# A change to a kernel

A Trainium2 kernel in raw Bass. Each change is traced through the code before it is run; then its result is given, and at the end why.

## The inputs

From the reference program:

~~~python
D_MODEL = 1024
BATCH = 1
SEQ = 256
DEPTH = 1
DEC_BATCH = 8
DEC_SEQ = 8
PAST_LEN = 2048
PAGE_SIZE = 128
MIX_WIDTH = D_MODEL
MOBA_HEADS = 8
MOBA_HEAD_DIM = 64
D_MOBA = MOBA_HEADS * MOBA_HEAD_DIM
MOBA_BLOCK = 256
MOBA_TOPK = 3
Q_BLOCK = 32
ROPE_THETA = 500000.0
ROPE_DIMS = MOBA_HEAD_DIM // 4
GLA_HEADS = 4
GLA_DK = 64
GLA_DV = 128
D_GLA_K = GLA_HEADS * GLA_DK
D_GLA = GLA_HEADS * GLA_DV
GLA_GATE_RANK = 16
GLA_GATE_NORM = 16.0
GLA_CHUNK = 64
D_FF = 2816
N_SUBLAYERS = 3
ALPHA = (2.0 * DEPTH) ** 0.25
BETA = (8.0 * DEPTH) ** -0.25
LN_EPS = 1e-5
RMS_EPS = 1e-6
MIX_COLS = (D_MOBA, D_MOBA, D_MOBA, D_GLA_K, D_GLA_K, D_GLA, D_GLA, GLA_GATE_RANK)
MIX_SPLITS = tuple(int(s) for s in np.cumsum(MIX_COLS)[:-1])
D_MIX_IN = int(sum(MIX_COLS))
kernel_name = 'hybrid_moba_gla_macaron_step'
_drawn_inputs = setup_inputs
def setup_inputs(seed: int = 0) -> dict:
    key = jax.random.key(seed)
    ks = jax.random.split(key, 21)
    n_pages = PAST_LEN // PAGE_SIZE
    n_phys = (DEC_BATCH * n_pages * 5) // 4
    def nrm(k, shape, scale):
        return jax.random.normal(k, shape, jnp.float32) * scale
    page_table = jax.random.permutation(ks[5], n_phys)[:DEC_BATCH * n_pages]
    page_table = page_table.reshape(DEC_BATCH, n_pages).astype(jnp.int32)
    return {
        'x_prompt': nrm(ks[0], (BATCH, SEQ, D_MODEL), 1.0),
        'x_sample': nrm(ks[1], (DEC_BATCH, DEC_SEQ, D_MODEL), 1.0),
        'cache_k': nrm(ks[2], (DEPTH, n_phys, PAGE_SIZE, MOBA_HEADS, MOBA_HEAD_DIM), 1.0),
        'cache_v': nrm(ks[3], (DEPTH, n_phys, PAGE_SIZE, MOBA_HEADS, MOBA_HEAD_DIM), 1.0),
        'state_gla': nrm(ks[4], (DEPTH, DEC_BATCH, GLA_HEADS, GLA_DK, GLA_DV), 1.0),
        'page_table': page_table,
        'c_prompt': nrm(ks[6], (BATCH, D_MODEL), 1.0),
        'c_sample': nrm(ks[7], (DEC_BATCH, D_MODEL), 1.0),
        'w_ada': nrm(ks[8], (DEPTH, D_MODEL, 3 * N_SUBLAYERS * D_MODEL), 0.5 * D_MODEL ** -0.5),
        'b_ada': nrm(ks[9], (DEPTH, 3 * N_SUBLAYERS * D_MODEL), 0.01),
        'ln_g': 1.0 + nrm(ks[10], (DEPTH, N_SUBLAYERS, D_MODEL), 0.01),
        'ln_b': nrm(ks[11], (DEPTH, N_SUBLAYERS, D_MODEL), 0.01),
        'w_ffn1_in': nrm(ks[12], (DEPTH, D_MODEL, 2 * D_FF), D_MODEL ** -0.5),
        'w_ffn1_out': nrm(ks[13], (DEPTH, D_FF, D_MODEL), BETA * D_FF ** -0.5),
        'w_mix_in': nrm(ks[14], (DEPTH, D_MODEL, D_MIX_IN), D_MODEL ** -0.5),
        'w_gk_up': nrm(ks[15], (DEPTH, GLA_GATE_RANK, D_GLA_K), GLA_GATE_RANK ** -0.5),
        'b_gk': nrm(ks[16], (DEPTH, D_GLA_K), 0.1),
        'gla_norm_g': 1.0 + nrm(ks[17], (DEPTH, GLA_DV), 0.01),
        'w_mix_out': nrm(ks[18], (DEPTH, MIX_WIDTH, D_MODEL), BETA * MIX_WIDTH ** -0.5),
        'w_ffn2_in': nrm(ks[19], (DEPTH, D_MODEL, 2 * D_FF), D_MODEL ** -0.5),
        'w_ffn2_out': nrm(ks[20], (DEPTH, D_FF, D_MODEL), BETA * D_FF ** -0.5),
    }
def setup_inputs(seed=0):
    import zlib
    import numpy as np
    out = dict(_drawn_inputs(seed))
    spreads = {}
    factors = {'ln_g': 3.106, 'gla_norm_g': 200.0, 'cache_v': 15.89, 'ln_b': 5.512, 'cache_k': 4.979}
    for name, (base, spread) in spreads.items():
        noise = np.random.default_rng([zlib.crc32(name.encode()), seed]).standard_normal(out[name].shape)
        drawn = base * np.exp(spread * noise) if base else spread * noise
        out[name] = __import__('jax').numpy.asarray(drawn.astype(out[name].dtype))
    for name, factor in factors.items():
        out[name] = (out[name] * factor).astype(out[name].dtype)
    return out
~~~

## The kernel

This version passes the check below. Parts that the changes do not touch are left out, as marked.

~~~python
from contextlib import ExitStack
import numpy as np
import concourse.bass as bass
from concourse import mybir
F32 = mybir.dt.float32
F32R = mybir.dt.float32r
I32 = mybir.dt.int32
ALU = mybir.AluOpType
ACT = mybir.ActivationFunctionType
X_AXIS = mybir.AxisListType.X
P = 128
D = 1024
KT = D // P
S = 256
NB, T = 8, 8
NS = NB * T
N = S + NS
TILES = [(0, P), (P, P), (S, NS)]
FF = 2816
FC = FF // P
H, HD = 8, 64
HP = H // 2
# ... lines 23 to 37 left out
STORED_MIX = 6
WORK = 9088
NPAIR = NB // 2
RING = 16
GROUPS = RING // 4
QR = H * T
CQ, CK, CV, CQG, CKG, CVG, CGG = 0, 4, 8, 12, 14, 16, 20
NCH = 24
SLOT = 2048
# ... lines 47 to 52 stand in the diff
        return 32
    return 32 * sum(1 for m in range(n % R, n + 1, R) if not MO <= m < MO + 2)
def is_ada(n):
    return n < F1 or (F1 <= n < O1 and (n - F1) % 2 == 1) or A2 <= n < MI
ADA_AT = {n: m for m, n in enumerate([n for n in range(END) if is_ada(n)])}
PAIR_AT = [0, 2, 1, 3] + list(range(4, 18))
WSLOTS = [n for n in range(END) if not is_ada(n)]
WPOS = {n: i for i, n in enumerate(WSLOTS)}
PARTS = [0 if is_ada(n) else 1 for n in range(END)]
def wbuf(n):
    return WPOS[n] % 2
# ... lines 64 to 69 left out
def mix_fills(k):
    fills = []
    if 3 <= k <= 6:
        fills += [("po", k - 3)]
# ... lines 74 to 94 left out
PAGE_GROUPS = [("k", 0, j, bi) for j in range(4) for bi in range(2)]
# ... lines 96 to 112 left out
for _i in range(NPAIR):
    _m = 5 * _i + 3
    if _i + 1 < NPAIR:
        PAGE_GROUPS += [("k", _i + 1, j, bi) for j in range(2) for bi in range(2)]
# ... lines 117 to 119 left out
    PAGE_GROUPS += [("v", _i, g, 0) for g in range(4)]
    if _i + 1 < NPAIR:
        PAGE_GROUPS += [("k", _i + 1, 2, bi) for bi in range(2)]
    PAGE_GROUPS += [("v", _i, g, 1) for g in range(4)]
    FILLS += [("p", _i, q) for q in range(5)]
    if _i + 1 < NPAIR:
        PAGE_GROUPS += [("k", _i + 1, 3, bi) for bi in range(2)]
# ... lines 127 to 130 left out
GROUP_AT = {key: n for n, key in enumerate(PAGE_GROUPS)}
# ... lines 132 to 135 left out
def place_groups():
    queue, last, buf, before = [(MI + x) % R for x in range(R)] + [IN_H], {}, [], []
    for n in range(len(PAGE_GROUPS)):
# ... lines 139 to 153 left out
        _, i, j, bi, p = key
# ... lines 155 to 168 left out
def shape_constants():
    p = np.arange(P)
    parts = {}
    parts["ident"] = np.eye(P)
    parts["comb"] = (np.arange(NC)[None] == p[:, None] % 32).astype(float)
    parts["mean"] = np.full((P, P), 1.0 / D)
    parts["gmean"] = np.full((P, P), 1.0 / GV)
    parts["eps"] = np.full((P, 1), LN_EPS)
# ... lines 177 to 183 left out
    parts["rot"] = rot
# ... lines 185 to 192 left out
    parts["cos"], parts["sin"] = cos, sin
# ... lines 194 to 196 left out
    parts["causal"] = np.concatenate([c1, c2], 1)
# ... lines 198 to 203 left out
    parts["own"] = own.reshape(P, -1)
    f = np.arange(4 * HD)[None]
    parts["diag"] = ((f // P == bi_[:, None]) & (f // HD % 2 == hh_[:, None])).astype(float)
    f = np.arange(HP * 2 * T)[None]
    parts["sel"] = ((f // 16 == c_[:, None]) & (f // 8 % 2 == bi_[:, None]) & (f % 8 == t_[:, None])).astype(float)
    tie = (np.arange(NBLK)[None, :] < np.arange(NBLK)[:, None]).astype(float)
    parts["tie"] = np.broadcast_to(tie.reshape(1, -1), (P, NBLK * NBLK))
    reset = np.ones((P, N))
    reset[:, [0] + [S + T * b for b in range(NB)]] = 0.0
    parts["reset"] = reset
# ... lines 214 to 217 left out
    parts["gmask"] = np.stack(masks, 1).reshape(P, -1).astype(float)
    parts["bmask"] = (np.arange(NB)[None] == q // T).astype(float)
    at, out = {}, []
    w = 0
    for name, a in parts.items():
# ... lines 223 to 226 left out
CAT, CTAB = shape_constants()
# ... lines 228 to 235 left out
def layer_kernel(nc, a, o):
    ctx = ExitStack()
    with ctx:
# ... lines 239 to 243 left out
        def C(name, rows=P):
            lo, hi = CAT[name]
            return cst[0:rows, lo:hi]
        with ExitStack() as weights:
            raw = sb("raw", [P, R, SLOT], F32, weights)
            wh = sb("wh", [P, 2, SLOT], F32R, weights)
            wl = sb("wl", [P, 2, SLOT], F32R, weights)
        ring = sb("ring", [P, RING, 512])
        kT = sb("kT", [P, 2, HP, 512])
        prob = sb("prob", [P, PAST])
        PT = sb("PT", [P, NPAGE, P])
        X = sb("X", [P, KT, N])
        Z = sb("Z", [P, KT, N])
# ... lines 257 to 259 left out
        Hh = sb("Hh", [P, KT, N], F32R)
        Hl = sb("Hl", [P, KT, N], F32R)
# ... lines 262 to 276 left out
        Qz = sb("Qz", [P, NB, HP, 32])
        knew = sb("knew", [P, HP, NS])
        vnew = sb("vnew", [P, H * HD])
        with ExitStack() as ffn:
            Gh = sb("Gh", [P, FC, N], F32R, ffn)
            Gl = sb("Gl", [P, FC, N], F32R, ffn)
        with ExitStack() as ends:
            sq = sb("sq", [P, 2, 2, N], F32, ends)
            xn = sb("xn", [P, 3, D], F32, ends)
            crow = sb("crow", [NC, D], F32, ends)
            csig = sb("csig", [NC, D], F32, ends)
            prow = sb("prow", [NPRM, P], F32, ends)
            scaled = sb("scaled", [P, KT, N], F32, ends)
        with ExitStack() as mixer:
            M = sb("M", [P, NCH, N], F32, mixer)
            W = sb("W", [P, WORK], F32, mixer)
            small = sb("small", [P, 192], F32, mixer)
        B = [ctx.enter_context(nc.psum_tensor(f"B{i}", [P, 512], F32)) for i in range(8)]
        OB = 2
        def split_view(t, n, kind):
            v = t[:, wbuf(n), :]
            if kind == "ffn_in":
                return v.rearrange("p (a k f) -> p a k f", a=2, k=KT)
            if kind == "wide":
                return v.rearrange("p (k f) -> p k f", k=KT)
            if kind == "ffn_out":
                return v[:, 0:11 * P].rearrange("p (k f) -> p k f", k=11)
            raise ValueError(kind)
        def raw_view(n):
            if n == MO:
                return M[:, :, :].rearrange("p c n -> p (c n)")[:, 0:SLOT]
            return W[:, 0:SLOT] if n == MO + 1 else raw[:, n % R, :]
        def landing(n):
            return landed_mo[n - MO] if MO <= n < MO + 2 else landed[n % R]
        def page_at(b, j):
            if b == IN_H:
                half = (pages_h, pages_l)[j // 2][:, HP:KT, :].rearrange("p c n -> p (c n)")
# ... lines 314 to 358 left out
        used = sem("used")
# ... lines 360 to 365 left out
        out_read = sem("out_read")
# ... lines 367 to 379 left out
        go_sq, go_r, go_o, go_hi, go_done = sem("go_sq"), sem("go_r"), sem("go_o"), sem("go_hi"), sem("go_done")
# ... lines 381 to 401 left out
        class At:
            def __init__(self, n0=0, i=0, step=0):
                self.n0, self.i = n0 + i * step, None
            def __call__(self, f, off=0):
                return f(self.n0 + off)
# ... lines 407 to 410 left out
        def _(sp):
# ... lines 412 to 415 left out
            mix_out = a["w_mix_out"].rearrange("(k p) f -> p k f", p=P)
            def wait_used(n):
                kind, i, g, bi = PAGE_GROUPS[n]
# ... lines 419 to 422 left out
            def wait_free(t):
                n = t.n0
                if n == MO:
                    wait_used(LAST_GROUP[IN_M])
                elif n == MO + 1:
                    wait_used(LAST_GROUP[IN_W])
                elif MO + 2 <= n < F2 + 2:
                    wait_used(LAST_GROUP[n % R])
                elif n >= R and is_ada(n - R):
                    sp.wait_ge(used, n - R + 1)
                elif n >= R:
                    sp.wait_ge(lo_ready, t(split_through, -R))
            def load_wide(t, src, c):
                c = c if isinstance(c, int) else sp.snap(c)
                dst = raw_view(t.n0).rearrange("p (k f) -> p k f", k=KT)
                wait_free(t)
                for ks in (slice(0, 4), slice(4, 8)):
                    sp.dma_start(dst[:, ks, :], src[:, ks, bass.ds(c, 256)]).then_inc(landing(t.n0), 16)
            def load_ada(n):
                turn, half = divmod(ADA_AT[n], 2)
                pair = PAIR_AT[turn]
                dst = raw[:, n % R, :].rearrange("p (k f) -> p k f", k=4)
                wait_free(At(n))
                for x in range(2):
                    sp.dma_start(dst[:, 2 * x:2 * x + 2, :],
                                 ada[:, 4 * half + 2 * x:4 * half + 2 * x + 2, 512 * pair:512 * pair + 512]
                                 ).then_inc(landed[n % R], 16)
            def load_ffn_in(t, src, c):
                c = c if isinstance(c, int) else sp.snap(c)
                dst = raw[:, t.n0 % R, :].rearrange("p (a k f) -> p a k f", a=2, k=KT)
                wait_free(t)
                for h in range(2):
                    sp.dma_start(dst[:, h, :, :], src[:, :, h, bass.ds(c, P)]).then_inc(landed[t.n0 % R], 16)
            def load_ffn_out(t, src, half, c):
                c = c if isinstance(c, int) else sp.snap(c)
                dst = raw[:, t.n0 % R, 0:11 * P].rearrange("p (k f) -> p k f", k=11)
                wait_free(t)
                for lo, hi in ((0, 6), (6, 11)):
                    sp.dma_start(dst[:, lo:hi, :], src[:, 11 * half + lo:11 * half + hi, bass.ds(c, P)]
                                 ).then_inc(landed[t.n0 % R], 16)
            def load_pages(n):
                kind, i, g, bi = PAGE_GROUPS[n]
# ... lines 465 to 470 left out
                if GROUP_BEFORE[n] is not None:
                    wait_used(GROUP_BEFORE[n])
                elif b == IN_H:
                    sp.wait_ge(used, MI + 12)
                elif b == IN_M:
                    sp.wait_ge(tp_filled, FILL_AT[("po", 3)] + 1)
# ... lines 477 to 501 left out
                    sp.dma_start(wgk[:, :], a["w_gk_up"]).then_inc(s_gla, 16)
                    sp.dma_start(pages[:, :], a["page_table"]).then_inc(s_pg, 16)
            for i in range(4):
                for j in range(4):
                    load_ffn_out(At(O1 + j, i, 4), ffn_out[0], j % 2, i * 256 + P * (j // 2))
            for k in range(6):
                load_ada(A2 + k)
            for n in range(12):
# ... lines 510 to 517 stand in the diff
            for i in range(5):
                for j in range(4):
                    load_ffn_in(At(F2 + 2 + j, i, 4), ffn_in[1], i * 512 + P * (2 + j))
            for i in range(4):
                for j in range(4):
                    load_ffn_out(At(O2 + j, i, 4), ffn_out[1], j % 2, i * 256 + P * (j // 2))
            for n, (half, t) in enumerate(Y_GROUPS):
                t0, tn = TILES[t]
                if n in Y_ON_ACT:
# ... lines 527 to 529 left out
                fs = slice(512 * half, 512 * half + 512)
                dst = o["y_prompt"][t0:t0 + tn, fs] if t < 2 else o["y_sample"][:, fs]
                sp.dma_start(dst, xn[0:tn, t, fs]).then_inc(y_stored, 16)
# ... lines 533 to 535 left out
        def _(pe):
            ident = C("ident")
            def wait_high(t):
                pe.wait_ge(hi_ready, t(split_through))
            def wait_low(t):
                pe.wait_ge(lo_ready, t(split_through))
            def product(out, t, high, low, xh, xl, start, stop, low_waited):
# ... lines 543 to 548 left out
                for k, w in enumerate(low):
                    m = pe.matmul(out, w, xh[k], start=False, stop=stop and k == last)
                return m
            def first_slot(t, kind, b0, s):
                vh, vl = split_view(wh, t.n0, kind), split_view(wl, t.n0, kind)
# ... lines 554 to 556 left out
                for h in range(2):
                    for k in range(KT):
# ... lines 559 to 561 left out
                        pe.matmul(B[b0 + h][:, 0:N], part(vh, h, k), Hh[:, k, :], start=(k == 0), stop=False)
                        pe.matmul(B[b0 + h][:, 0:N], part(vh, h, k), Hl[:, k, :], start=False, stop=False)
                wait_low(t)
                for h in range(2):
                    for k in range(KT):
                        m = pe.matmul(B[b0 + h][:, 0:N], part(vl, h, k), Hh[:, k, :], start=False, stop=(k == KT - 1))
                m.then_inc(used, 1)
            def pair_slot(t, kind, b0):
                vh, vl = split_view(wh, t.n0, kind), split_view(wl, t.n0, kind)
                wait_high(t)
                xh, xl = [Hh[:, k, :] for k in range(KT)], [Hl[:, k, :] for k in range(KT)]
                for h in range(2):
                    if kind == "ffn_in":
                        high, low = [vh[:, h, k, :] for k in range(KT)], [vl[:, h, k, :] for k in range(KT)]
                    else:
# ... lines 577 to 582 stand in the diff
                wait_high(t)
                ks = range(11 * half, 11 * half + 11)
                product(B[bank][:, 0:N], t, [vh[:, k, :] for k in range(11)], [vl[:, k, :] for k in range(11)],
                        [Gh[:, k, :] for k in ks], [Gl[:, k, :] for k in ks],
                        half == 0, half == 1, False).then_inc(used, 1)
            def ada_slot(n):
                pair, half = divmod(ADA_AT[n], 2)
                v = raw[:, n % R, :].rearrange("p (k f) -> p k f", k=4)
# ... lines 591 to 596 left out
                m.then_inc(used, 1)
# ... lines 598 to 604 left out
            def hidden_out(base, read):
                for i in range(4):
                    for j in range(4):
                        if j % 2 == 0:
                            pe.wait_ge(out_read, i * 2 + (read + j // 2 - 1))
# ... lines 610 to 629 left out
            def x_tile(k):
                if k == 2:
                    pe.wait_ge(out_read, 1)
# ... lines 633 to 660 left out
            for i in range(11):
                for j in range(2):
                    pe.wait_ge(out_read, i * 2 + (READ["F1"] + j - 1))
                    if i == 0 and j == 0:
                        first_slot(At(F1), "ffn_in", 0, 0)
                    else:
                        pair_slot(At(F1 + 4 * i + 2 * j), "ffn_in", 2 * j)
# ... lines 668 to 672 left out
            hidden_out(O1, READ["O1"])
# ... lines 674 to 683 left out
            pe.wait_ge(out_read, READ["MI"])
            def turn_bank(key):
                n, m = FILL_AT[key], BEFORE[FILL_AT[key]]
                if m is not None:
# ... lines 688 to 694 left out
            def wait_dve(key):
                pe.wait_ge(tp_dve, dve_through(FILL_AT[key]))
# ... lines 697 to 700 left out
            def turn_keys(i, j, bi):
                at = wait_pages(("k", i, j, bi))
                for p in range(4):
                    bank = turn_bank(("k", i, j, bi, p))
                    for c in range(HP):
                        m = pe.transpose(bank[:, c * P:(c + 1) * P], at[p][:, c * P:(c + 1) * P], ident)
                    m.then_inc(tp_filled, 1)
            def scores(i, j):
                if 4 * i + j >= 2:
                    pe.wait_ge(s_act, 4 * i + j - 1)
                for bi in range(2):
                    wait_act(("k", i, j, bi, 3))
                    wait_dve(("k", i, j, bi, 3))
                    for c in range(HP):
# ... lines 715 to 717 left out
            def own_scores(i):
                bank = turn_bank(("own", i))
                for bi in range(2):
                    for c in range(HP):
# ... lines 722 to 724 left out
            def turn_probs(i):
                for q in range(5):
                    bank = turn_bank(("p", i, q))
                    pe.wait_ge(exp_done, 9 * i + min(2 * q + 2, 9))
                    if q < 4:
                        for p in range(4):
                            at = (4 * q + p) * P
                            m = pe.transpose(bank[:, p * P:(p + 1) * P], prob[:, at:at + P], ident)
# ... lines 733 to 741 stand in the diff
                            wait_act(("p", i, g))
                        else:
                            wait_dve(("p", i, g))
                    if i >= 1 and g == 0:
                        pe.wait_ge(om_ready, i)
                    for p in range(4):
                        for c in range(HP):
# ... lines 749 to 754 stand in the diff
                                  vnew[:, c * P:(c + 1) * P], start=False, stop=True)
                m.then_inc(pv_out, 1)
            def pick_heads(i):
                bank = turn_bank(("pick", i))
                pe.wait_ge(om_ready, i + 1)
                for bi in range(2):
                    m = pe.matmul(bank[:, 0:HP * 2 * T], om[:, bi * P:(bi + 1) * P], C("sel"), start=(bi == 0),
                                  stop=(bi == 1))
                m.then_inc(tp_filled, 1)
            def prompt_scores(h):
                bank = turn_bank(("ps", h))
                rows = slice(HD * (h % 2), HD * (h % 2) + HD)
# ... lines 767 to 775 left out
            def prompt_values(c):
                bank = turn_bank(("po", c))
                wait_act(("pt", 2 * c + 1))
                for hh in range(2):
                    o_ = bank[HD * hh:HD * hh + HD, :]
                    vs, pT = slice((2 * c + hh) * HD, (2 * c + hh + 1) * HD), ppT[hh]
# ... lines 782 to 785 left out
            def level(lv):
# ... lines 787 to 789 left out
                for t in tiles:
                    t0 = TILES[t][0]
                    i0 = t0 if lv < 5 else P
                    for h in range(GH):
                        rows = slice(GK * (h % 2), GK * (h % 2) + GK)
# ... lines 795 to 799 left out
                if lv == 0:
                    banks = [turn_bank(("ga2", odd)) for odd in range(2)]
                    for h in range(GH):
                        rows = slice(GK * (h % 2), GK * (h % 2) + GK)
# ... lines 804 to 807 left out
            def gla_out(h):
# ... lines 809 to 812 left out
                rows, c, vs = slice(GK * (h % 2), GK * (h % 2) + GK), h // 2, slice(h * GV, (h + 1) * GV)
# ... lines 814 to 817 left out
                for b in range(NB):
                    bs = slice(S + T * b, S + T * (b + 1))
# ... lines 820 to 837 left out
            def state_prompt():
                bank = turn_bank(("sp",))
                wait_act(("kd", 0))
                for c in range(GP):
                    cs = slice(c * 256, (c + 1) * 256)
# ... lines 843 to 846 left out
            def state_sample(b):
                bank = turn_bank(("ss", b))
                pe.wait_ge(km_ready, b + 1)
                for c in range(GP):
                    cs = slice(c * 256, (c + 1) * 256)
# ... lines 852 to 879 left out
            def gates():
# ... lines 881 to 883 left out
                for k in range(KT):
                    pe.matmul(rg[0:RANK, 0:N], wrgh[:, k, :], Hh[:, k, :], start=(k == 0), stop=False)
                    pe.matmul(rg[0:RANK, 0:N], wrgh[:, k, :], Hl[:, k, :], start=False, stop=False)
                    m = pe.matmul(rg[0:RANK, 0:N], wrgl[:, k, :], Hh[:, k, :], start=False, stop=(k == KT - 1))
# ... lines 888 to 894 left out
            def rotate(c):
                pe.wait_ge(out_read, READ["MI"] + c // 2 + 1)
# ... lines 897 to 904 left out
            def gap(n):
# ... lines 906 to 917 left out
                if n == 8:
                    pe.wait_ge(out_read, READ["MI"] + 8)
                    turn_back("nv", CV)
                if n == 10:
                    pe.wait_ge(out_read, READ["MI"] + 10)
                    turn_back("nvg", CVG)
            first_slot(At(MI), "wide", 0, 1)
            gap(0)
            for n in range(1, 12):
                pe.wait_ge(out_read, READ["MI"] + n - 1)
                pair_slot(At(MI + n), "wide", 2 * (n % 2))
                gap(n)
            pe.wait_ge(out_read, READ["MI"] + 12)
# ... lines 931 to 952 left out
            for i in range(NPAIR):
                m0 = 5 * i + 3
                if i + 1 < NPAIR:
# ... lines 956 to 965 left out
                    values(i, 0)
# ... lines 967 to 969 left out
                    values(i, 1)
                    scores(i + 1, 2)
                    own_scores(i + 1)
                    turn_keys(i + 1, 3, 0)
                    turn_keys(i + 1, 3, 1)
                    point(m0 + 4)
                    scores(i + 1, 3)
                    pick_heads(i)
                else:
                    point(m0)
# ... lines 980 to 993 stand in the diff
            pe.wait_ge(out_read, READ["F2"])
            first_slot(At(F2), "ffn_in", 0, 2)
            pair_slot(At(F2 + 1), "ffn_in", 2)
            for i in range(5):
                for j in range(4):
                    pe.wait_ge(out_read, i * 4 + (READ["F2"] + j + 1))
                    pair_slot(At(F2 + 2 + j, i, 4), "ffn_in", 2 * (j % 2))
            pe.wait_ge(g_ready, 2 * FC)
            hidden_out(O2, READ["O2"])
# ... lines 1003 to 1013 left out
        def _(act):
# ... lines 1015 to 1017 left out
            def high(t):
                n = t.n0
                act.wait_ge(landing(n), landed_need(n))
                if before_refill(n):
                    act.wait_ge(used, before_refill(n))
                act_(wh[:, wbuf(n), :], raw_view(n)).then_inc(hi_ready, 1)
            def round_input(s, lo=0, hi=KT):
                src = scaled if s else Z
                act.wait_ge(hs_ready, s + 1 + (1 if s or lo else 0))
                act_(Hh[:, lo:hi, S:N], src[:, lo:hi, S:N]).then_inc(hh_ready, 1)
                for k in range(lo, hi):
                    act.wait_ge(h_ready, KT * s + k + 1)
                    if s:
                        act_(Hh[:, k, 0:S], src[:, k, 0:S], ACT.Identity, bias=mod[:, 3 * s * KT + k, 0:1]
                             ).then_inc(hh_ready, 1)
                    else:
                        act_(Hh[:, k, 0:S], src[:, k, 0:S]).then_inc(hh_ready, 1)
# ... lines 1035 to 1051 left out
            def ada_rows(pair, last):
                act.wait_ge(used, last + 1)
# ... lines 1054 to 1069 left out
            for i in range(11):
                for j in range(2):
                    act.wait_ge(used, F1 + 4 * i + 2 * j + 1)
                    act.wait_ge(out_read, i * 2 + (READ["F1"] + j - 1))
# ... lines 1074 to 1091 left out
            def keys_act(i, j, bi):
                for p in range(4):
                    key = ("k", i, j, bi, p)
                    if on_act(key):
# ... lines 1096 to 1098 left out
                        else:
                            act.wait_ge(used, MI + 12)
                        act_(kT[:, bi, :, p * P:(p + 1) * P], tb(key).rearrange("p (c s) -> p c s", c=HP)
# ... lines 1102 to 1107 left out
            def exps(i, lo, hi):
                if lo == 0:
# ... lines 1110 to 1114 left out
                for n in range(lo, hi):
# ... lines 1116 to 1125 left out
            def out_high(i):
                wait_fill(("pick", i))
                act_(Hh[:, 0:HP, S + 2 * T * i:S + 2 * T * (i + 1)],
                     tb(("pick", i))[:, 0:HP * 2 * T].rearrange("p (c s) -> p c s", c=HP)).then_inc(o_hi, 1)
# ... lines 1130 to 1135 left out
            def prompt_high(c):
                wait_fill(("po", c))
                act_(Hh[:, c, 0:S], tb(("po", c))[:, 0:S]).then_inc(po_hi, 1)
            def prompt_turned(h):
                wait_fill(("pt", h))
                if h >= 2:
                    wait_fill(("po", h // 2 - 1))
# ... lines 1143 to 1151 left out
            def mix(k):
# ... lines 1153 to 1184 left out
                if k == 18:
                    act.wait_ge(go_o, 1)
                    act.wait_ge(v_used, v_index(2, 0, 3) + 1)
                    act_(Hh[:, HP:KT, :].rearrange("p c n -> p (c n)"), gtmp).then_inc(go_hi, 1)
            def turned_back(name, dst):
                for t, (_, tn) in enumerate(TILES):
# ... lines 1191 to 1193 left out
                    act_(dst[0:tn, t, :], tb((name, t))[0:tn, :]).then_inc(tp_act, 1)
            for n in range(12):
                act.wait_ge(used, MI + n + 1)
                c, b0 = 2 * MI_TILES[n], 2 * (n % 2)
                if n < 10:
                    act_(M[:, c, :], B[b0][:, 0:N]).then_inc(act_step, 1)
                    step.k += 1
                    act_(M[:, c + 1, :], B[b0 + 1][:, 0:N]).then_inc(out_read, 1)
# ... lines 1202 to 1214 left out
                if n == 4:
                    act.wait_ge(roped, 4)
                    act.wait_ge(q_zero, 1)
                    for hh in range(2):
                        for bi in range(2):
                            rows = slice(HD * hh, HD * hh + HD)
                            act_(Qz[rows, :, :, :].rearrange("p (i two) c s -> p two i c s", two=2
                                                             )[:, bi, :, :, 16 * bi + T * hh:16 * bi + T * hh + T],
                                 M[rows, CQ:CQ + HP, S:N].rearrange("p c (i two t) -> p two i c t", two=2, t=T)[:, bi]
                                 ).then_inc(q_ready, 1)
                if n == 5:
                    act.wait_ge(roped, 8)
                    act_(knew[:, :, :], M[:, CK:CK + HP, S:N]).then_inc(new_ready, 1)
# ... lines 1228 to 1260 left out
            for i in range(NPAIR):
                m0 = 5 * i + 3
                if i + 1 < NPAIR:
# ... lines 1264 to 1278 left out
                    scores_out(i + 1, 2)
                    keys_act(i + 1, 3, 0)
                    keys_act(i + 1, 3, 1)
                    point(m0 + 4)
                    scores_out(i + 1, 3)
                    out_high(i)
                else:
                    exps(i, 0, 9)
                    point(m0)
# ... lines 1288 to 1296 stand in the diff
            norm_root(1)
            round_input(2)
            for k in range(2):
                act.wait_ge(used, F2 + k + 1)
                act_(sg[:, k, :], B[2 * k][:, 0:N], ACT.Sigmoid).then_inc(sig_ready, 1)
                high(At(F2 + k + 2))
            for i in range(5):
                for j in range(4):
                    act.wait_ge(used, At(F2 + 2 + j, i, 4)(lambda m: m + 1))
                    act.wait_ge(out_read, i * 4 + (READ["F2"] + j + 1))
# ... lines 1307 to 1322 left out
                act.wait_ge(y_T, n + 1)
                act_(xn[0:tn, t, 512 * half:512 * (half + 1)], Y_BANKS[n][0:tn, :]).then_inc(y_act, 1)
        @block.vector
        def _(dve):
            step = Steps(dve, dve_step)
            def f32(v):
                return v.bitcast(F32)
            def low(t):
                n = t.n0
                dve.wait_ge(hi_ready, t(split_through))
                if before_refill(n):
                    dve.wait_ge(used, before_refill(n))
                dve.tensor_tensor(wl[:, wbuf(n), :], raw_view(n), f32(wh[:, wbuf(n), :]), ALU.subtract
                                  ).then_inc(lo_ready, 1)
            def add_bias(bank, col, lo, hi):
                src = B[bank][:, col:col + NC * (hi - lo)].rearrange("p (m c) -> p m c", c=NC)
                bias = prmT[:, lo:hi].unsqueeze(2).broadcast_to([P, hi - lo, NC])
                step(dve.tensor_tensor(mod[:, lo:hi, :], src, bias, ALU.add))
            def scale_vec(m):
                v = mod[:, m * KT:(m + 1) * KT, :]
                step(dve.tensor_scalar(v, v, 1.0, None, ALU.add))
            def gate_vec(m, w):
                v = mod[:, m * KT:(m + 1) * KT, :]
                step(dve.tensor_scalar(v, v, 1.0, w, ALU.add, ALU.mult))
            def samples(m):
                return mod[:, m * KT:(m + 1) * KT, 1:NC].unsqueeze(3).broadcast_to([P, KT, NB, T])
            def fuse_affine(s):
                sc, sh = mod[:, (3 * s + 1) * KT:(3 * s + 2) * KT, :], mod[:, 3 * s * KT:(3 * s + 1) * KT, :]
                lo = (s - 1) * KT
                g, b = [prmT[:, PRM_AT[name] + lo:PRM_AT[name] + lo + KT].unsqueeze(2).broadcast_to([P, KT, NC])
# ... lines 1353 to 1356 left out
            def modulate(s, lo=0, hi=KT):
                dst = scaled if s else Z
                ds = dst[:, lo:hi, S:N].rearrange("p k (b t) -> p k b t", b=NB)
                src = (Z if s else X)[:, lo:hi, S:N]
                if s:
                    r = rstd[:, S:N].unsqueeze(1).broadcast_to([P, KT, NS])
                    step(dve.tensor_tensor(dst[:, :, S:N], src, r, ALU.mult))
                    src = dst[:, :, S:N]
                step(dve.tensor_tensor(ds, src.rearrange("p k (b t) -> p k b t", b=NB), samples(3 * s + 1)[:, lo:hi],
                                       ALU.mult))
                dve.tensor_tensor(ds, ds, samples(3 * s)[:, lo:hi], ALU.add).then_inc(hs_ready, 1)
                def prompt(k):
                    sc = mod[:, (3 * s + 1) * KT + k, 0:1]
                    if s:
                        m = dve.scalar_tensor_tensor(out=dst[:, k, 0:S], in0=Z[:, k, 0:S], scalar=sc, in1=rstd[:, 0:S],
                                                     op0=ALU.mult, op1=ALU.mult)
                    else:
                        m = dve.tensor_scalar(dst[:, k, 0:S], X[:, k, 0:S], sc, mod[:, k, 0:1], ALU.mult, ALU.add)
                    m.then_inc(h_ready, 1)
                def rest(k):
                    dve.wait_ge(hh_ready, rounded(s, k))
                    hh = f32(Hh[:, k, 0:S])
                    if s:
                        m = dve.scalar_tensor_tensor(out=Hl[:, k, 0:S], in0=dst[:, k, 0:S],
                                                     scalar=mod[:, 3 * s * KT + k, 0:1], in1=hh, op0=ALU.add,
                                                     op1=ALU.subtract)
                    else:
                        m = dve.tensor_tensor(Hl[:, k, 0:S], dst[:, k, 0:S], hh, ALU.subtract)
                    m.then_inc(hl_ready, 1)
                prompt(lo)
                prompt(lo + 1)
                dve.wait_ge(hs_ready, s + 1 + (1 if s or lo else 0))
                dve.wait_ge(hh_ready, rounded(s, lo) - 1)
                dve.tensor_tensor(Hl[:, lo:hi, S:N], dst[:, lo:hi, S:N], f32(Hh[:, lo:hi, S:N]), ALU.subtract
                                  ).then_inc(hl_ready, 1)
                for k in range(lo, hi):
                    dve.wait_ge(h_ready, KT * s + k + 1)
                    rest(k)
                    if k + 2 < hi:
# ... lines 1396 to 1401 left out
            def residual(k, bank, g, last, done):
                one = lambda v: v.rearrange("p o n -> p (o n)")
                if isinstance(k, int):
                    zk, xk = Z[:, k, :], X[:, k, :]
                    gp, gs = mod[:, g * KT + k, 0:1], mod[:, g * KT + k, 1:NC]
                else:
                    zk, xk = one(Z[:, bass.ds(k, 1), :]), one(X[:, bass.ds(k, 1), :])
                    gp = one(mod[:, bass.ds(k + g * KT, 1), 0:1])
                    gs = one(mod[:, bass.ds(k + g * KT, 1), 1:NC])
                step(dve.tensor_scalar(zk[:, 0:S], bank[:, 0:S], gp, None, ALU.mult))
                m = dve.tensor_tensor(zk[:, S:N].rearrange("p (b t) -> p b t", b=NB),
                                      bank[:, S:N].rearrange("p (b t) -> p b t", b=NB),
                                      gs.unsqueeze(2).broadcast_to([P, NB, T]), ALU.mult)
                if last:
                    m.then_inc(out_read, 1)
                    dve.wait_ge(out_read, done)
                else:
                    step(m)
                dve.scalar_tensor_tensor(out=zk, in0=xk, scalar=ALPHA, in1=zk, op0=ALU.mult, op1=ALU.add
                                         ).then_inc(z_ready, 1)
            def norm(s, between=lambda: None):
                two = lambda v: v.unsqueeze(1).broadcast_to([P, 2, N])
                dve.wait_ge(mean_ready, s + 1)
                for j in range(4):
                    zj = Z[:, 2 * j:2 * j + 2, :]
                    dve.tensor_tensor(zj, zj, two(MEAN), ALU.subtract).then_inc(d_ready, 1)
# ... lines 1428 to 1431 left out
            def hidden(k, j, read):
                step(dve.tensor_tensor(hf[:, j, :], sg[:, j, :], B[2 * j][:, 0:N], ALU.mult))
                dve.tensor_tensor(hf[:, j, :], hf[:, j, :], B[2 * j + 1][:, 0:N], ALU.mult).then_inc(out_read, 1)
                dve.wait_ge(out_read, read)
                if isinstance(k, int):
                    gh, gl = Gh[:, k, :], Gl[:, k, :]
                else:
                    gh, gl = [v[:, bass.ds(k, 1), :].rearrange("p o n -> p (o n)") for v in (Gh, Gl)]
                step(dve.tensor_copy(gh, hf[:, j, :]))
                dve.tensor_tensor(gl, hf[:, j, :], f32(gh), ALU.subtract).then_inc(g_ready, 1)
# ... lines 1442 to 1444 left out
            dve.tensor_copy(prmT[:, :], B[1][:, 0:NPRM]).then_inc(out_read, 1)
            dve.wait_ge(out_read, 1)
            for lo, hi in ((0, KT // 2), (KT // 2, KT)):
                dve.wait_ge(ada_comb, 4 if lo else 2)
                add_bias(7 if lo else 6, NC * lo, lo, hi)
                add_bias(7 if lo else 6, NC * (KT + lo), KT + lo, KT + hi)
                scale = mod[:, KT + lo:KT + hi, :]
                step(dve.tensor_scalar(scale, scale, 1.0, None, ALU.add))
                dve.wait_ge(x_copied, hi)
                modulate(0, lo, hi)
            low(At(F1))
            low(At(F1 + 2))
            for i in range(11):
                for j in range(2):
                    dve.wait_ge(sig_ready, i * 2 + (j + 1))
                    hidden(i * 2 + j, j, i * 2 + (READ["F1"] + j + 1))
                    low(At(F1 + 2 * j + 4 if 2 * i + j < 20 else O1 + j, i if 2 * i + j < 20 else 0, 4))
# ... lines 1462 to 1469 left out
            dve.tensor_tensor(wrgl[:, :, :], wrg[:, :, :], f32(wrgh[:, :, :]), ALU.subtract).then_inc(rg_lo, 1)
            for i in range(4):
                for j in range(4):
                    if j % 2:
                        dve.wait_ge(used, At(O1 + j, i, 4)(lambda m: m + 1))
                        residual(i * 2 + j // 2, B[j // 2], 2, True, i * 2 + (READ["O1"] + j // 2 + 1))
                    if 4 * i + j < 14:
                        low(At(O1 + j + 2, i, 4))
            norm(0)
            modulate(1)
            low(At(MI))
            low(At(MI + 1))
# ... lines 1482 to 1491 left out
            def keys_dve(i, j, bi):
                for p in range(4):
                    key = ("k", i, j, bi, p)
                    if not on_act(key):
# ... lines 1496 to 1498 left out
                        dve.tensor_copy(kT[:, bi, :, p * P:(p + 1) * P], tb(key).rearrange("p (c s) -> p c s", c=HP)
# ... lines 1500 to 1506 left out
            def own(i):
                n = FILL_AT[("own", i)]
                wait_fill(("own", i))
                dst = prob_own[:, 0:NS]
                dve.tensor_tensor(dst, tb(("own", i))[:, 0:NS], own_mask[:, i, :], ALU.add).then_inc(tp_dve, 1)
                dve.wait_ge(tp_dve, dve_through(n))
                dve.tensor_reduce(bmax[:, NBLK:NBLK + 1], dst, X_AXIS, ALU.max).then_inc(own_ready, 1)
# ... lines 1514 to 1537 left out
            def probs_dve(i, q):
# ... lines 1539 to 1541 left out
                if q < 4:
                    dst, src = PT[:, 4 * q:4 * q + 4, :], tb(("p", i, q)).rearrange("p (k s) -> p k s", k=4)
                else:
                    dst, src = PT_own, tb(("p", i, q))[:, 0:P]
                dve.tensor_copy(dst, src).then_inc(tp_dve, 1)
# ... lines 1547 to 1553 left out
            def out_low(i):
                dve.wait_ge(o_hi, i + 1)
                ts = slice(S + 2 * T * i, S + 2 * T * (i + 1))
                dve.tensor_tensor(Hl[:, 0:HP, ts], tb(("pick", i))[:, 0:HP * 2 * T].rearrange("p (c s) -> p c s", c=HP),
                                  f32(Hh[:, 0:HP, ts]), ALU.subtract).then_inc(tp_dve, 1)
# ... lines 1559 to 1577 left out
            def prompt_low(c):
                dve.wait_ge(po_hi, c + 1)
                dve.tensor_tensor(Hl[:, c, 0:S], tb(("po", c))[:, 0:S], f32(Hh[:, c, 0:S]), ALU.subtract
                                  ).then_inc(tp_dve, 1)
            PS = GK ** -0.5
            def level_diff(lv):
# ... lines 1584 to 1591 left out
                m = dve.tensor_tensor(v[0], v[1], ref, ALU.subtract)
# ... lines 1593 to 1607 left out
            def level_masks(lv):
                mk = gmask[:, lv, :].unsqueeze(1).unsqueeze(1).broadcast_to([P, 2, GP, P])
                dst = att[:, 0:2, :, :]
                for odd in range(2):
# ... lines 1612 to 1614 left out
                    to = (masked if lv else dst).rearrange("p t (h two) i -> p two t h i", two=2)[:, odd]
# ... lines 1616 to 1626 left out
                else:
                    dve.tensor_tensor(dst, dst, masked, ALU.add).then_inc(att_ready, 1)
# ... lines 1629 to 1646 left out
            def state_new(b):
                wait_fill(("ss", b))
                src = tb(("ss", b)).rearrange("p (c h v) -> p c h v", c=GP, h=2)
                for h in range(2):
                    rows = slice(GK * h, GK * h + GK)
# ... lines 1652 to 1656 left out
            def mix(k):
# ... lines 1658 to 1665 left out
                if k == 12:
                    wait_fill(("po", 3))
# ... lines 1668 to 1670 left out
                    step(dve.tensor_tensor(tD[:, :, 0:S], bb[:, :, 0:S], bb[:, :, S - 1:S].broadcast_to([P, 2, S]),
                                           ALU.subtract))
                    bs = bb[:, :, S:N].rearrange("p c (b t) -> p c b t", b=NB)
                    dve.tensor_tensor(tD[:, :, S:N].rearrange("p c (b t) -> p c b t", b=NB), bs,
                                      bs[:, :, :, T - 1:T].broadcast_to([P, 2, NB, T]), ALU.subtract).then_inc(kd_diff, 1)
# ... lines 1676 to 1698 left out
                if k == 19:
                    dve.wait_ge(go_hi, 1)
                    dve.tensor_tensor(Hl[:, HP:KT, :].rearrange("p c n -> p (c n)"), gtmp,
                                      f32(Hh[:, HP:KT, :]).rearrange("p c n -> p (c n)"), ALU.subtract
                                      ).then_inc(go_done, 1)
# ... lines 1704 to 1719 left out
            def gates_out():
                dve.wait_ge(g_ln, 1)
                step(dve.tensor_scalar(tD[:, :, :], tD[:, :, :], 0.0, None, ALU.min))
                step(dve.tensor_tensor(tD[:, :, :], tD[:, :, :], tQ[:, :, :], ALU.subtract))
                for c in range(GP):
                    step(dve.tensor_tensor_scan(bb[:, c, :], C("reset"), tD[:, c, :], 0.0, ALU.mult, ALU.add))
            for n in range(12):
# ... lines 1727 to 1733 left out
                if n < 10:
                    low(At(MI + n + 2))
                else:
                    for h in range(2):
# ... lines 1738 to 1740 left out
                        if h:
                            m.then_inc(out_read, 1)
                            dve.wait_ge(out_read, READ["MI"] + n + 1)
# ... lines 1744 to 1751 left out
                if n == 5:
                    dve.wait_ge(out_read, READ["MI"] + 6)
# ... lines 1754 to 1775 left out
            for i in range(NPAIR):
# ... lines 1777 to 1800 left out
                    own(i + 1)
                    own_heads(i)
                    keys_dve(i + 1, 3, 0)
                    keys_dve(i + 1, 3, 1)
                    point(m0 + 4)
                else:
                    point(m0)
                    probs_dve(i, 0)
                    probs_dve(i, 1)
# ... lines 1810 to 1824 stand in the diff
            modulate(2)
            for k in range(2):
                dve.wait_ge(sig_ready, FC + k + 1)
                hidden(k, k, READ["F2"] + k + 1)
                low(At(F2 + k + 2))
            for i in range(5):
                for j in range(4):
                    dve.wait_ge(sig_ready, i * 4 + (FC + 3 + j))
                    hidden(i * 4 + (2 + j), j % 2, i * 4 + (READ["F2"] + 3 + j))
                    low(At(F2 + 4 + j, i, 4))
                    if i < 2:
                        stream(1, 4 * i + j)
            for i in range(3):
                for j in range(4):
                    if j % 2:
                        dve.wait_ge(used, At(O2 + j, i, 4)(lambda m: m + 1))
                        residual(i * 2 + j // 2, B[j // 2], 8, True, i * 2 + (READ["O2"] + j // 2 + 1))
                    low(At(O2 + j + 2, i, 4))
            low(At(O2 + 14))
            dve.wait_ge(used, O2 + 14)
            residual(6, B[0], 8, True, READ["O2"] + 7)
            low(At(O2 + 15))
            dve.wait_ge(used, O2 + 16)
            residual(7, B[1], 8, True, READ["O2"] + 8)
# ... lines 1849 to 1931 left out
~~~

## The check

Each version is built for the chip and then run in the instruction-level simulator with its race detector on. The run must end, and the outputs must be finite and agree with the reference within bounds. A version can fail by a data race, a semaphore race, a deadlock, NaN or inf, wrong values, a read of memory that it has not written, or a refusal by the build. The simulator fills memory that was never written with NaN and refuses most reads of bytes that still belong to an earlier tile. The race detector takes semaphore waits and drains, with what follows from them, as order. Queue order serves between TensorE's matmuls and transposes, except in the row-tile case below; on another engine it does not order a compute instruction's write after an earlier compute instruction's read, whatever the distance. It also counts as data races, when nothing orders them, two engines on one PSUM bank and 32-partition quadrant, reads included; two matmuls from different row tiles of one tiling mode into one bank and quadrant; and two Pool instructions in which different Q7 cores both read or both write the same 16 partitions, the cores being counted from each operand's start partition. A wait on an engine's compute instruction covers its earlier compute instructions. Most reads of SBUF or PSUM bytes last written under another tensor's name are refused, padding included.

## Change 1, to the kernel above

~~~diff
--- before.py
+++ after.py
@@ -47,6 +47,7 @@
 R = 4
 A1, F1, O1, A2, MI, MO, F2, O2, END = 0, 8, 52, 68, 74, 86, 90, 112, 128
 MI_TILES = [0, 1, 2, 3, 6, 7, 4, 5, 8, 9, 10, 11]
+MO_BANKS = [0, 3, 5, 0]
 READ = {"F1": 1, "O1": 23, "MI": 31, "MO": 43, "F2": 47, "O2": 69}
 def landed_need(n):
     if MO <= n < MO + 2:
@@ -510,8 +511,11 @@
                 load_wide(At(MI + n), mix_in, 256 * MI_TILES[n])
             sp.wait_ge(s_pg, 16)
             for n in range(len(PAGE_GROUPS)):
+                for k in range(2):
+                    if n == len(PAGE_GROUPS) - 6 + 2 * k:
+                        load_wide(At(MO + k), mix_out, 256 * k)
                 load_pages(n)
-            for k in range(4):
+            for k in range(2, 4):
                 load_wide(At(MO + k), mix_out, 256 * k)
             for k in range(2):
                 load_ffn_in(At(F2 + k), ffn_in[1], P * k)
@@ -577,6 +581,31 @@
                         fs = slice(h * P, (h + 1) * P)
                         high, low = [vh[:, k, fs] for k in range(KT)], [vl[:, k, fs] for k in range(KT)]
                     m = product(B[b0 + h][:, 0:N], t, high, low, xh, xl, True, True, h == 1)
+                m.then_inc(used, 1)
+            def early_slot(k):
+                t = At(MO + k)
+                vh, vl = split_view(wh, t.n0, "wide"), split_view(wl, t.n0, "wide")
+                parts = [(c, 0, N) for c in range(HP, KT)] + [(c, 0, S) for c in range(HP)]
+                wait_high(t)
+                for h in range(2):
+                    for c, lo, hi in parts:
+                        out, w = B[MO_BANKS[k] + h][:, lo:hi], vh[:, c, h * P:(h + 1) * P]
+                        pe.matmul(out, w, Hh[:, c, lo:hi], start=(c == HP), stop=False)
+                        pe.matmul(out, w, Hl[:, c, lo:hi], start=False, stop=False)
+                wait_low(t)
+                for h in range(2):
+                    for c, lo, hi in parts:
+                        pe.matmul(B[MO_BANKS[k] + h][:, lo:hi], vl[:, c, h * P:(h + 1) * P], Hh[:, c, lo:hi],
+                                  start=False, stop=False)
+            def late_slot(k):
+                t = At(MO + k)
+                vh, vl = split_view(wh, t.n0, "wide"), split_view(wl, t.n0, "wide")
+                for h in range(2):
+                    out, fs = B[MO_BANKS[k] + h][:, S:N], slice(h * P, (h + 1) * P)
+                    for c in range(HP):
+                        pe.matmul(out, vh[:, c, fs], Hh[:, c, S:N], start=False, stop=False)
+                        pe.matmul(out, vh[:, c, fs], Hl[:, c, S:N], start=False, stop=False)
+                        m = pe.matmul(out, vl[:, c, fs], Hh[:, c, S:N], start=False, stop=(c == HP - 1))
                 m.then_inc(used, 1)
             def hidden_slot(t, half, bank):
                 vh, vl = split_view(wh, t.n0, "ffn_out"), split_view(wl, t.n0, "ffn_out")
@@ -733,9 +762,9 @@
                     else:
                         m = pe.transpose(bank[:, 0:P], prob_own, ident)
                     m.then_inc(tp_filled, 1)
-            def values(i, bi):
+            def values(i, bi, lo=0, hi=4):
                 out = B[OB][:, bi * P:(bi + 1) * P]
-                for g in range(4):
+                for g in range(lo, hi):
                     at = wait_pages(("v", i, g, bi))
                     if bi == 0:
                         if on_act(("p", i, g)):
@@ -749,6 +778,8 @@
                             m = pe.matmul(out[32 * c:32 * c + 32, :], PT[:, 4 * g + p, 32 * c:32 * c + 32],
                                           at[p][:, c * P:(c + 1) * P], start=(g == 0 and p == 0), stop=False)
                     m.then_inc(v_used, 1)
+                if hi < 4:
+                    return
                 wait_dve(("p", i, 4))
                 for c in range(HP):
                     m = pe.matmul(out[32 * c:32 * c + 32, :], PT_own[:, 32 * c:32 * c + 32],
@@ -980,14 +1011,19 @@
                     turn_probs(i)
                     point(m0 + 1)
                     values(i, 0)
-                    values(i, 1)
+                    pe.wait_ge(go_done, 1)
+                    wait_dve(("po", HP - 1))
+                    early_slot(0)
+                    values(i, 1, 0, 2)
+                    early_slot(1)
+                    values(i, 1, 2, 4)
                     pick_heads(i)
-            pe.wait_ge(go_done, 1)
             wait_dve(("pick", NPAIR - 1))
-            for k in range(4):
-                if k >= 2:
-                    pe.wait_ge(out_read, READ["MO"] + k - 1)
-                pair_slot(At(MO + k), "wide", 2 * (k % 2))
+            late_slot(0)
+            late_slot(1)
+            pair_slot(At(MO + 2), "wide", MO_BANKS[2])
+            pe.wait_ge(out_read, READ["MO"] + 1)
+            pair_slot(At(MO + 3), "wide", MO_BANKS[3])
             norm_mean(1)
             norm_var(1)
             keep_busy(B[2], 12)
@@ -1288,9 +1324,9 @@
                     probs_act(i)
                     point(m0 + 1)
                     act.wait_ge(s_out, 8 * NPAIR)
-                    out_high(i)
                     high(At(MO))
                     high(At(MO + 1))
+                    out_high(i)
             for k in range(4):
                 high(At(MO + k + 2))
             norm_squares(1)
@@ -1810,15 +1846,15 @@
                     totals(i)
                     probs_dve(i, 4)
                     point(m0 + 1)
+                    low(At(MO))
+                    low(At(MO + 1))
                     own_heads(i)
                     out_low(i)
-                    low(At(MO))
-                    low(At(MO + 1))
             dve.wait_ge(stored, STORED_MIX * 16)
             for k in range(4):
                 dve.wait_ge(used, MO + k + 1)
-                residual(2 * k, B[2 * (k % 2)], 5, False, None)
-                residual(2 * k + 1, B[2 * (k % 2) + 1], 5, True, READ["MO"] + k + 1)
+                residual(2 * k, B[MO_BANKS[k]], 5, False, None)
+                residual(2 * k + 1, B[MO_BANKS[k] + 1], 5, True, READ["MO"] + k + 1)
                 if k < 3:
                     low(At(MO + k + 2))
             norm(1, lambda: low(At(F2 + 1)))
~~~

### Trace

1. The diff, in order.
- `MO_BANKS = [0, 3, 5, 0]`: slot MO uses B0/B1, MO+1 B3/B4, MO+2 B5/B6, MO+3 B0/B1.
- SP: `load_wide` for MO and MO+1 moves in front of page groups `len-6` and `len-4`; MO+2 and MO+3 stay after the pages. Touches M, W and `landed_mo`.
- PE: new `early_slot` and `late_slot`, reading `wh`, `wl`, `Hh`, `Hl` and writing B0, B1, B3, B4.
- PE: `values` gains `lo, hi`, with a return when `hi < 4`.
- PE, last pair: the `go_done` wait moves up, a wait on `("po", HP - 1)` is added, and the early slots go between the value passes; the final MO loop is rewritten.
- ACT and DVE: `high`/`low` of MO and MO+1 move before `out_high(3)`, `own_heads(3)` and `out_low(3)`.
- DVE: `residual` reads the `MO_BANKS` banks.

2. SP, real numbers. The opening list has 8 key groups; pairs 0 to 2 add 8 key groups and all four pairs add 8 value groups, so the printed lines give 8 + 24 + 32 = 64. The last eight are v(3,0..3,0) and v(3,0..3,1). MO therefore loads before group 58, v(3,2,0), and MO+1 before group 60, v(3,0,1). Could SP block on its own later load? `wait_free` does `wait_used(LAST_GROUP[IN_M])` and `wait_used(LAST_GROUP[IN_W])`. This holds only if those groups are at most 57 and 59. The placement in `place_groups` is left out, so the bound is neither shown nor contradicted.

3. Given those bounds, the circle through PE is traced. The MO load needs at most group 57, which PE uses in `values(3, 0)` before `early_slot(0)`. The MO+1 load needs at most 59, v(3,3,0), also in `values(3, 0)`. Groups 60 and 61 follow on SP and serve `values(3, 1, 0, 2)`; 62 and 63 serve the second half. MO+2 and later loads can wait for groups up to 63, but PE reaches those without needing MO+2. No circle arises.

4. Bytes under the early loads. `raw_view(MO)` is the first 2048 floats of M, and 2048/320 = 6.4, so channels 0 to 6 (CQ and CK). The printed readers of those channels are in the MI phase. The later GLA channels start at CQG = 12. For W[:, 0:2048] the layout is left out. The wait on the last group stored there is kept, and a page group is 4 × 512 = 2048 floats. No printed reader of those bytes comes after that wait.

5. ACT. After `point(m0 + 1)` and the unchanged `act.wait_ge(s_out, 8 * NPAIR)` come `high(MO)`, `high(MO+1)`, `out_high(3)`. `out_high(3)` waits for the pick fill, which PE issues after both early slots. In the old order `high(MO)` would have stood behind that fill and the early slot would have waited for ever; the move is needed and made. The incrementer of `s_out` is left out. The printed uses do not show it depending on `values(3, 1)`.

6. DVE. `probs_dve(i, 4)`, `point(m0 + 1)`, `low(MO)`, `low(MO+1)`, then `own_heads(3)`, `out_low(3)`. `values(3, 0)` needs the five probability turns, three of them earlier on DVE and two in ACT's earlier `probs_act(i)`. `early_slot(0)` needs `go_done`, issued by mix 19, which the moved `low` calls do not precede. PE then runs `values(3, 1)` and `pv_out`, DVE runs `own_heads`, PE waits `om_ready` in `pick_heads`, ACT runs `out_high`, and DVE `out_low`. The chain ends.

7. Operands of `early_slot`. `parts` is c = 4..7 on columns 0:320, then c = 0..3 on 0:256. For c ≥ 4, Hh is written by ACT mix 18 and Hl by DVE mix 19 after `go_hi`; `pe.wait_ge(go_done, 1)` covers both. For c < 4, `prompt_low(c)` waits `po_hi >= c + 1`, then increments `tp_dve`; waiting for po 3 covers the earlier DVE ones. Columns S:N of c < 4 are not touched early. Weights: `wait_high` precedes the first `vh` use and `wait_low` the first `vl` use.

8. Does the split sum stay whole? Per half, Hh at c = 4 has `start=True` over 0:320, which clears the bank's bits and sets those columns. The Trainium skill's PSUM page says that later matmuls without the first flag add where the bit is set, column by column. The products high·Hh, high·Hl and low·Hh occur once for every c: on 0:S all early, on S:N four c early and four late. The h = 1 start is in the next bank, B1 or B4, so it clears nothing of h = 0. The prompt columns get no `stop=True`, but the skill says the last flag behaves as the plain one. Closed.

9. Does anything start again in B0, B1, B3 or B4 between early and late? `values(3, 1, ...)` writes B2 (`OB = 2`). `values(3, 1, 0, 2)` starts at g = 0, p = 0; the second call has g = 2, 3 with no start, then the own part and `pv_out`. Only `pick_heads(3)` takes a turn bank, whose number is left out; a clash with B3 or B4 would spoil slot MO+1. B5/B6 is written only after `wait_dve(("pick", NPAIR - 1))`, so those banks or B7 would be safe for the pick.

10. Earlier readers of the early banks. `turn_probs(3)` waits for `exp_done` up to 9·3 + 9 = 36, after ACT has taken the last scores; the score waits lag by two tiles, which suits two banks, though their lines are left out. For B3/B4 the five p turns are waited for in `values(3, 0)`, p4 by `wait_dve(("p", i, 4))`. GLA readers ahead of `go_hi` on ACT and `go_done` on DVE are covered by the `go_done` wait. The exact fills of mix 18 and 19 are left out.

11. `late_slot` reads Hh/Hl at 0:HP, S:N. `out_low(3)` waits `o_hi >= 4` and increments `tp_dve`, and PE waits for the pick there, so all four pairs are in. `used` rises once per slot, in `late_slot`, hence `before_refill` for MO+2 cannot free `wh` or `wl` until the late products are done. The counts stay MO+1..MO+4.

12. Final banks. MO+2 writes B5/B6 after the pick drain. MO+3 reuses B0/B1 after `out_read >= READ["MO"] + 1`, which `residual(1, ..., True, ...)` increments after both reads of slot 0. The removed wait for k = 3 (`READ["MO"] + 2`) guarded old B2/B3; new slot 3 does not touch B3/B4. DVE reads B0/B1, B3/B4, B5/B6, B0/B1, matching PE.

13. One more place: `norm_mean(1)` follows MO+3 while DVE may still read B3 to B6. Previously it could overlap only reads of B0 to B3. The banks of MEAN and the variance, and the `z_ready` waits, are left out. If MEAN lay in B3 to B6, its first matmul could meet a residual read; B2 and B7 are the banks the new list avoids. Open but not shown.

14. Row tiles: the early and late products use all 128 partitions, as do the value products, and they lie in different banks. Shapes 128 × 320, 256 or 64 fit one 512-float bank.

15. Weighing: no printed line gives a fault. The moves on SP, ACT and DVE agree with the PE order. The remaining risks are unseen placements: the last groups in M and W, the pick bank and the MEAN bank. The riskiest new access is the late accumulation onto the early sum in B3/B4, closed by the single start in `start=(c == HP)` and by the `wait_dve(("pick", NPAIR - 1))` ahead of `late_slot(0)`. Forecast: it passes.

Verdict before the run: it passes the check (chance of passing: 70 in 100).

### Result

The version read memory that it had not written, or went out of bounds.

~~~text
RuntimeError: Attempt to read data for sbuf tensor PT (id: 13) accessed memory that's potentially conflicting with
  - wl (line 241, 
~~~

## Trying a fix

The message refuses a read of `PT` because its bytes conflict with `wl`; line 241 belongs to the `wl` entry, and the text is cut after it. With the printed allocations in order, raw, wh and wl take 8192, 4096 and 4096 floats. After that scope, ring takes 8192, kT 4096, prob 2048 and PT 2048. Thus `prob` lies on `wl[:, 0]` and `PT` on `wl[:, 1]`. `WPOS` gives MO 50 and MO+1 51, so `low(At(MO + 1))` writes PT's bytes. The change moved it ahead of `own_heads(3)`, while the value products still read `PT`. Slot MO is safe: the probability turns have consumed `prob`. This repair writes that low half after `values(3, 1)`, so its products move to the late part; the early high products of MO+1 can stay.

~~~diff
--- before.py
+++ after.py
@@ -593,4 +593,10 @@
                         pe.matmul(out, w, Hh[:, c, lo:hi], start=(c == HP), stop=False)
                         pe.matmul(out, w, Hl[:, c, lo:hi], start=False, stop=False)
+                if k == 0:
+                    early_low(k)
+            def early_low(k):
+                t = At(MO + k)
+                vl = split_view(wl, t.n0, "wide")
+                parts = [(c, 0, N) for c in range(HP, KT)] + [(c, 0, S) for c in range(HP)]
                 wait_low(t)
                 for h in range(2):
@@ -1021,4 +1027,5 @@
             wait_dve(("pick", NPAIR - 1))
             late_slot(0)
+            early_low(1)
             late_slot(1)
             pair_slot(At(MO + 2), "wide", MO_BANKS[2])
@@ -1848,7 +1855,7 @@
                     point(m0 + 1)
                     low(At(MO))
-                    low(At(MO + 1))
                     own_heads(i)
                     out_low(i)
+                    low(At(MO + 1))
             dve.wait_ge(stored, STORED_MIX * 16)
             for k in range(4):
~~~

`low(At(MO + 1))` again follows `own_heads(3)` and `out_low(3)`, and its place in the `lo_ready` count is unchanged. PE waits for it only in `early_low(1)`, after the pick, so no circle arises. Each product still occurs once, and `used` rises once per slot. The first fault may have hidden a clash of the pick bank with B3/B4, or of the MEAN bank with a residual read; both rest on left-out lines. A pass is likelier than not. Chance of passing: 76 in 100.

The patched version passed the check.

The pass bears out the order `own_heads(i)`, `out_low(i)`, `low(At(MO + 1))`; no hunk was run alone, and the patched version was not run on a chip. It cures the fault. Given up is the early start of slot MO+1's 16 matmuls on `vl`; its high products stay early. The try's 2048 floats for `prob` and `PT` rest on the left-out values of `PAST` and `NPAGE`. No other printed place needs mending.

## Why change 1 failed

The deciding rule is in the check's text: most reads of bytes last written under another tensor's name are refused, this one of `PT` among them. `early_slot(1)` waited for the moved write, and `values(i, 1, 2, 4)` came after it, so those reads met foreign bytes. On a chip, by the code (not run), weight remainders would be multiplied as probabilities. Before the change, `low` followed `out_low(i)`, which waits for `o_hi`, hence for the pick that PE issues after all values.

The trace in hindsight. Step 6 stopped short. It quoted the new order `low(MO)`, `low(MO+1)`, `own_heads(3)`, `out_low(3)` and tested it only for deadlock. Step 7 then took `wait_low` as enough for `vl`, without asking what else lives in the bytes that `low` writes. Step 4 checked the bytes under the landing views in M and W, but no step visited the destinations `wl[:, wbuf(n), :]` and `wh[:, wbuf(n), :]`.

The diff itself puts `values(i, 1, 2, 4)`, which reads `PT[:, 4 * g + p, ...]`, after `early_slot(1)`. So the failure is certain on every schedule, and step 15's statement that no printed line gives a fault is false. Slot 0 over `prob` was safer: `low(MO)` follows `probs_dve(i, 4)`, whose turns come last in `turn_probs`, and the patched version keeps it there.

To carry over. When a change moves a write earlier into a buffer whose allocation scope has closed, work out in bytes which later tensors lie over the slot it uses, and check that every read of what they hold at that point is ordered before the new write.
